# Two-layer modulated transformer trunk: attention, latent attention, pooling, Strassen feed-forward

A Trainium2 kernel in Tile, and a series of changes to it. Each change is traced through the code, then its result is given.

The kernel runs a two-layer trunk on data held with channels on the partitions, in two halves of 512 columns. Each operand of `mm3` is split from fp32 into an F32R high part and a remainder, and `mm3` makes one product from three matmuls. `Ffn` does the first four pairs of the up projection in `plain` and the other 18 in `strassen`, stores the activated pairs in the DRAM tile `z`, and `down` reads them back. While `strassen` runs, `between` builds layer 1's modulation on VectorE, and `defer` holds the closing `columns` matmuls back until the host-side clock kept by `spend` has passed their delay. Tile orders the engines from the order of the code, and the tiles of one tag share the slots of that tag.

## The inputs

The reference program's inputs, by name, type and shape:

~~~text
x: float32 [1, 1024, 1024]
c: float32 [1, 1024]
ada_w: float32 [2, 1024, 6144]
ada_b: float32 [2, 6144]
ln_mix_g: float32 [2, 1024]
ln_mix_b: float32 [2, 1024]
ln_ffn_g: float32 [2, 1024]
ln_ffn_b: float32 [2, 1024]
ev_w_in: float32 [1, 1024, 3656]
ev_conv_w: float32 [1, 3, 512]
ev_w_out: float32 [1, 1024, 1024]
od_w_in: float32 [1, 1024, 1184]
pool_w: float32 [1, 4, 128, 128]
pool_scale: float32 [1, 512]
q_norm_g: float32 [1, 384]
w_uq: float32 [1, 384, 768]
kv_norm_g: float32 [1, 256]
w_ukv: float32 [1, 256, 1024]
od_w_out: float32 [1, 1024, 1024]
ffn_w_up: float32 [2, 1024, 5632]
ffn_conv_w: float32 [2, 3, 5632]
ffn_w_down: float32 [2, 2816, 1024]
~~~

## The kernel

This version passes the check below. Parts that the changes do not touch are left out, as marked.

~~~python
import numpy as np
from contextlib import ExitStack
import concourse.bass as bass
import concourse.tile as tile
from concourse import mybir
from concourse._compat import with_exitstack
F32 = mybir.dt.float32
F32R = mybir.dt.float32r
I32 = mybir.dt.int32
BF16 = mybir.dt.bfloat16
AF = mybir.ActivationFunctionType
ALU = mybir.AluOpType
AX = mybir.AxisListType
PSUM = bass.MemoryType.PSUM
P = 128
D = 1024
S = 1024
KD = D // P
HALF = 512
DEPTH = 2
D_FF = 2816
NPAIR = D_FF // P
GRP = NPAIR // 2
ALPHA = (2 * DEPTH) ** 0.25
LN_EPS = 1e-5
RMS_EPS = 1e-6
TOPK = 256
BIG = 1e30
LOWEST = -3e38
NEGMASK = -float(2 ** 100)
NH = 8
AHEAD = 600
PAIRED = (0, 4, 1, 5, 2, 6, 3, 7)
PLAIN = 4
ZBUFS = 12
ZRAW = 8
def _tiles(w, cols):
    w = np.asarray(w)
    k = w.shape[0] // P
    return np.ascontiguousarray(
        w[:, cols].reshape(k, P, -1).transpose(1, 0, 2).reshape(P, -1)
    )
def _chan(v):
    v = np.asarray(v)
    return np.ascontiguousarray(v.reshape(-1, P).T)
# ... lines 46 to 175 left out
def trunk(ctx, tc, t, out):
    nc = tc.nc
    V, A, G, T = nc.vector, nc.scalar, nc.gpsimd, nc.tensor
    def pool(name, bufs=1, side="left", space=None):
        if space is not None:
            return tc.tile_pool(name=name, bufs=bufs, space=space, reuse_waits="tile")
        return tc.tile_pool(name=name, bufs=bufs, side=side, reuse_waits="tile")
# ... lines 183 to 185 left out
    dram = ctx.enter_context(tc.tile_pool(name="dram", bufs=1, space=bass.MemoryType.DRAM))
# ... lines 187 to 189 left out
    def spend(us):
        clock[0] += us
    def defer(delay, fn):
        later.append((clock[0] + delay, len(later), fn))
        later.sort(key=lambda e: e[0])
    def tick():
        while later and later[0][0] <= clock[0]:
            later.pop(0)[2]()
    def drain():
        while later:
            later.pop(0)[2]()
    def load(dst, src, eng=None):
        (eng or nc.sync).dma_start(dst, src)
    def const(name, shape, dt=F32, src=None):
        c = cpool.tile(shape, dt, name=name)
        load(c, t[src or name])
        return c
    def bank(name):
        return mm.tile([P, HALF], F32, tag="mm", name=name)
    aux = [None]
    def bank2(name):
        return aux[0].tile([P, S], F32, tag="s", name=name)
    def bank_aux(name):
        return aux[0].tile([P, HALF], F32, tag="aux", name=name)
    def half(hf):
        return slice(hf * HALF, (hf + 1) * HALF)
    def split(hi, lo, src, lo_eng="dve"):
        A.copy(hi, src)
        (V if lo_eng == "dve" else G).tensor_tensor(lo, src, hi.bitcast(F32), ALU.subtract)
    def fetch(src, name):
        raw = wpool.tile([P, 1024], F32, tag="raw", name=f"raw_{name}", bufs=2)
        load(raw[:, : src.shape[-1]], src)
        return raw
    def divide(raw, n, name, lo_eng="dve"):
        hi = wpool.tile([P, 1024], F32R, tag="whi", name=f"whi_{name}")
        lo = wpool.tile([P, 1024], F32R, tag="wlo", name=f"wlo_{name}")
        split(hi[:, :n], lo[:, :n], raw[:, :n], lo_eng=lo_eng)
        return hi[:, :n], lo[:, :n]
    def weights(src, name, lo_eng="dve"):
        raw = fetch(src, name)
        with tc.high_priority(offset=AHEAD):
            return divide(raw, src.shape[-1], name, lo_eng)
    def mm3(ps, w, x, start, stop, more=False):
        (wh, wl), (xh, xl) = w, x
        T.matmul(ps, lhsT=wh, rhs=xh, start=start, stop=False, skip_group_check=more)
        T.matmul(ps, lhsT=wh, rhs=xl, start=False, stop=False, skip_group_check=more)
        T.matmul(ps, lhsT=wl, rhs=xh, start=False, stop=stop, skip_group_check=more)
        spend(3 * max(ps.shape[-1], 60) / 2400.0)
    def project(ps, w, m, xs):
        n = len(xs)
        for k in range(n):
            o = slice(k * m, (k + 1) * m)
            mm3(ps, (w[0][:, o], w[1][:, o]), xs[k], k == 0, k == n - 1)
        tick()
    ident = const("ident", [P, P], src="c_id")
    ones_d = cpool.tile([P, P], F32, name="ones_d")
    V.memset(ones_d, 1.0 / D)
    ones = wpool.tile([P, 1024], F32, tag="raw", name="ones", bufs=2)[:, :2]
    V.memset(ones, 1.0)
    ones_r = cpool.tile([P, 2], F32R, name="ones_r")
    V.tensor_copy(ones_r, ones)
    cT = wpool.tile([P, 1024], F32, tag="raw", name="cT", bufs=2)[:, :KD]
# ... lines 252 to 254 left out
    cond = cpool.tile([P, KD], F32, name="cond")
    A.activation(cond, cT, AF.Silu)
    eps_ln = cpool.tile([P, 1], F32, name="eps_ln")
    V.memset(eps_ln, LN_EPS)
    eps_rms = cpool.tile([P, 1], F32, name="eps_rms")
    V.memset(eps_rms, RMS_EPS)
    mod = [cpool.tile([P, 6, KD], F32, name=f"mod{l}") for l in range(DEPTH)]
    def columns(hi, lo, n):
        ps = bank("cs")
        for j in range(n):
            for x in (hi, lo):
                T.matmul(
                    ps[:, 2 * j : 2 * j + 2],
                    lhsT=x[:, j * P : (j + 1) * P],
                    rhs=ones_r,
                    start=x is hi,
                    stop=x is lo,
                )
        spend(0.06 * n)
        return ps[:, : 2 * n].rearrange("p (a b) -> p a b", b=2)[:, :, 0]
    def set_mod(l, part, c0, c1, ps):
        o = l * 48 + part * 8
        m_ = mod[l][:, part, c0:c1]
        V.tensor_tensor(m_, ps, ada_b[:, o + c0 : o + c1], ALU.add)
        if part % 3:
            V.tensor_scalar(m_, m_, 1.0, None, ALU.add)
    def modulation(tp, l, part, c, delay, bufs=1, raws=6):
        if l:
            acc = bank_aux("mod_acc")
        else:
            acc = tp.tile([P, HALF], F32, tag="mod_acc", name="mod_acc", bufs=bufs)
        for k in range(KD):
            raw = tp.tile([P, HALF], F32, tag="mod_raw", name="mod_raw", bufs=raws)
            load(raw, t["ada_w"][l, part, c, k])
            if k == 0:
                V.tensor_scalar(acc, raw, cond[:, 0:1], None, ALU.mult)
            else:
                V.scalar_tensor_tensor(acc, raw, cond[:, k : k + 1], acc, ALU.mult, ALU.add)
        hi = tp.tile([P, HALF], F32R, tag="mod_hi", name="mod_hi", bufs=bufs)
        lo = tp.tile([P, HALF], F32R, tag="mod_lo", name="mod_lo", bufs=bufs)
        split(hi, lo, acc)
        defer(delay, lambda: set_mod(l, part, 4 * c, 4 * c + 4, columns(hi, lo, 4)))
    def lnp(which, l):
        o = (which * DEPTH + l) * 8
        return ln[:, o : o + 8]
    def affine(name, l, mix, ml, mp):
        g, b = (lnp(0, l), lnp(1, l)) if mix else (lnp(2, l), lnp(3, l))
        f = cpool.tile([P, 4, KD], F32, tag="affine", name=name, bufs=2)
# ... lines 303 to 308 left out
    xa_dram = dram.tile([2, KD, P, HALF], F32, name="xa_dram")
    class Stream:
        def __init__(self, name, norm=True):
            self.s = ExitStack()
            hp = self.s.enter_context(pool(f"h_{name}", side="right"))
            self.t = [hp.tile([P, 2, KD, HALF], F32R, name=f"h_{name}_{i}") for i in range(2)]
            self.name, self.n = name, ExitStack()
            if norm:
                self.open_norm("0")
        def open_norm(self, e):
            self.r = self.n.enter_context(pool(f"r{e}_{self.name}", bufs=10, side="right"))
            self.tmp = self.n.enter_context(pool(f"ln{e}_{self.name}", bufs=2, side="right"))
        def xs(self, hf):
            return [(self.t[hf][:, 0, k], self.t[hf][:, 1, k]) for k in range(KD)]
        def close_norm(self):
            self.n.close()
        def close(self):
            self.n.close()
            self.s.close()
    class Norm:
        def __init__(self, st, hf, gate, first=False):
            self.st, self.hf, self.gate, self.first = st, hf, gate, first
            self.r = [None] * KD
            self.acc = st.tmp.tile([P, HALF], F32, tag="acc", name="ln_acc")
        def residual(self, dt, ps):
            xa = self.st.tmp.tile([P, HALF], F32, tag="xa", name="xa")
            if self.first:
                load(xa, t["xT"][dt, :, half(self.hf)])
                G.tensor_scalar(xa, xa, ALPHA, 0.0, ALU.mult, ALU.add)
            else:
                load(xa, xa_dram[self.hf, dt])
            self.r[dt] = self.st.r.tile([P, HALF], F32, tag="r", name="r")
            self.gated(dt, ps, xa)
        def more(self, dt, ps):
            self.gated(dt, ps, self.r[dt])
        def gated(self, dt, ps, x):
            with tc.high_priority(offset=AHEAD):
                V.scalar_tensor_tensor(
                    self.r[dt], ps, self.gate[:, dt : dt + 1], x, ALU.mult, ALU.add
                )
        def add(self, dt):
            if dt == 1:
                G.tensor_tensor(self.acc, self.r[0], self.r[1], ALU.add)
            elif dt > 1:
                G.tensor_tensor(self.acc, self.acc, self.r[dt], ALU.add)
        def finish(self, f, h, dst=None, keep=False):
            self.f, self.h, self.dst, self.keep = f, h, dst, keep
            defer(3.0, self.mean)
        def mean(self):
# ... lines 358 to 361 left out
            acc = [tmp.tile([P, HALF], F32, tag=f"sq{e}", name="ln_sq", bufs=1) for e in range(2)]
            for dt in range(KD):
# ... lines 364 to 367 left out
                else:
                    sq = tmp.tile([P, HALF], F32, tag="sq", name="sq")
# ... lines 370 to 373 left out
        def var(self):
# ... lines 375 to 379 left out
            rstd = tmp.tile([P, HALF], F32, tag="acc", name="rstd")
            A.activation(rstd, var, AF.Sqrt, bias=eps_ln)
            V.reciprocal(rstd, rstd)
            for dt in PAIRED:
                V.tensor_tensor(r[dt], r[dt], rstd, ALU.mult)
                xo = tmp.tile([P, HALF], F32, tag="xo", name="xo")
# ... lines 386 to 392 left out
                h32 = r[dt] if self.keep else tmp.tile([P, HALF], F32, tag="h32", name="h32")
# ... lines 394 to 397 left out
    class Early:
        def __init__(self, wsrc, k0, gate, first, ysplit, pool):
            self.pool = pool
            self.wsrc, self.k0, self.gate, self.first, self.ysplit = wsrc, k0, gate, first, ysplit
            self.steps = [(0, dt) for dt in range(KD)]
            self.loaded, self.ready = [], []
        def fetch(self):
            if not self.steps:
                return
            hf, dt = self.steps.pop(0)
            raw = self.pool.tile([P, 1024], F32, tag="raw", name=f"raw_{self.wsrc}_e", bufs=2)
            load(raw[:, :HALF], t[self.wsrc][dt][:, self.k0 * P : (self.k0 + 4) * P])
            load(raw[:, HALF:], t["xT"][dt, :, half(hf)] if self.first else xa_dram[hf, dt])
            self.loaded.append((hf, dt, raw))
        def prepare(self):
            if not self.loaded:
                return
            hf, dt, raw = self.loaded.pop(0)
            hi = wpool.tile([P, 1024], F32R, tag="whi", name=f"whi_{self.wsrc}_e")
            lo = wpool.tile([P, 1024], F32R, tag="wlo", name=f"wlo_{self.wsrc}_e")
            split(hi[:, :HALF], lo[:, :HALF], raw[:, :HALF])
            if self.first:
                G.tensor_scalar(raw[:, HALF:], raw[:, HALF:], ALPHA, 0.0, ALU.mult, ALU.add)
            self.ready.append((hf, dt, raw, hi, lo))
        def product(self):
            if self.ready:
                hf, dt, raw, hi, lo = self.ready[0]
                self.ps = bank("early")
                project(self.ps, (hi, lo), P, self.xs)
        def store(self):
            if self.ready:
                hf, dt, raw, hi, lo = self.ready.pop(0)
                xa, ps = raw[:, HALF:], self.ps
                V.scalar_tensor_tensor(xa, ps, self.gate[:, dt : dt + 1], xa, ALU.mult, ALU.add)
                load(xa_dram[hf, dt], xa)
        def stages(self):
            self.fetch()
            yield
            yield
            while self.loaded or self.ready:
                if self.loaded[0][1] == 0:
                    self.xs = []
# ... lines 440 to 448 left out
    def out_proj(st, wsrc, k0, ysplit, gate, f, first):
        for hf in range(2):
            ks = range(8) if hf else range(k0, k0 + 4)
            xs = ysplit(hf, ks)
            nm = Norm(st, hf, gate, first and hf)
            for dt in range(KD):
                src = t[wsrc][dt][:, ks[0] * P : (ks[-1] + 1) * P]
                w = weights(src, f"{wsrc}_{hf}_{dt}", lo_eng="pool" if hf else "dve")
                ps = bank("oproj")
                project(ps, w, P, xs)
                nm.residual(dt, ps)
                nm.add(dt)
            nm.finish(f, st, keep=hf == 1)
            st.kept = nm.r
    class Ffn:
        def __init__(self, l, st, gate, f, dst, between):
            self.l, self.st, self.gate, self.f, self.dst = l, st, gate, f, dst
            self.between = between
            self.z = dram.tile([NPAIR, P, S], F32, name=f"z{l}")
            with ExitStack() as s:
                self.bp = s.enter_context(pool(f"blk{l}"))
                self.taps = self.bp.tile([P, 2 * NPAIR, 3], F32, name=f"taps{l}")
                load(self.taps, t["ffn_conv"][l])
                self.t2, self.t3, self.t4 = (
                    self.bp.tile([P, 2, 4, HALF], F32R, name=f"t{e}_{l}") for e in (2, 3, 4)
                )
                with ExitStack() as u:
                    self.cv = u.enter_context(pool(f"cv{l}", bufs=2))
                    self.plain()
                    st.close_norm()
# ... lines 479 to 481 left out
            with ExitStack() as s:
                st.open_norm("1")
                self.zp = s.enter_context(pool(f"zp{l}"))
                self.down()
        def activate(self, pr, hf, us):
            y = []
            for n, (c, u) in enumerate(zip((pr, NPAIR + pr), us)):
                y.append(self.cv.tile([P, HALF], F32, tag=f"cv{n}", name="cv"))
                A.activation(y[n], u[:, 0:HALF], AF.Copy, scale=self.taps[:, c, 0:1])
                for k in (1, 2):
                    V.scalar_tensor_tensor(
                        y[n], u[:, k : k + HALF], self.taps[:, c, k : k + 1], y[n],
                        ALU.mult, ALU.add,
                    )
            A.activation(y[1], y[1], AF.Silu)
            V.tensor_tensor(y[0], y[0], y[1], ALU.mult)
            return lambda eng=None: load(self.z[pr, :, half(hf)], y[0], eng)
        def plain(self):
            l, st = self.l, self.st
            with ExitStack() as s:
                tmp = s.enter_context(pool(f"plain{l}"))
                self.stores = []
                halo = tmp.tile([P, 2 * PLAIN, 2], F32, name=f"halo{l}")
                V.memset(halo, 0.0)
                for hf in range(2):
                    xs = st.xs(hf)
                    if hf:
                        self.sums()
                    for pr in range(PLAIN):
                        last = hf and pr == PLAIN - 1
                        w, ps = [], []
                        for n in range(2):
                            c = pr + n * NPAIR
                            w.append(weights(t["w_up"][l, c], f"up{l}_{hf}_{c}", "pool" if hf else "dve"))
                            ps.append(bank("up"))
                            if not last:
                                self.part(ps[n], w[n], xs, PAIRED if hf else range(KD))
                        if last:
                            for ks in (range(4), range(4, 8)):
                                for n in range(2):
                                    self.part(ps[n], w[n], xs, ks)
                                if ks[0] == 0:
                                    self.first_sum()
                        us = []
                        for n in range(2):
                            u = tmp.tile([P, HALF + 2], F32, tag="u", name="u", bufs=3)
                            V.tensor_copy(u[:, 0:2], halo[:, 2 * pr + n])
                            A.copy(u[:, 2:], ps[n])
                            if hf == 0:
                                V.tensor_copy(halo[:, 2 * pr + n], u[:, HALF:])
                            us.append(u)
                        store = self.activate(pr, hf, us)
                        if hf == 0:
                            store()
                        else:
                            self.stores.append(store)
        def part(self, ps, w, xs, ks):
            for n, k in enumerate(ks):
                o = slice(k * P, (k + 1) * P)
                mm3(
                    ps, (w[0][:, o], w[1][:, o]), xs[k],
                    n == 0 and k == 0, n == len(ks) - 1 and k == KD - 1,
                )
            tick()
        def sums(self):
            st = self.st
            self.t1 = []
            for k in range(4):
                b11, b21 = (st.tmp.tile([P, HALF], F32, tag="h32", name="blk") for _ in range(2))
# ... lines 551 to 554 left out
                t1 = st.tmp.tile([P, HALF], F32, tag=("xa", "acc")[k // 2], name="t1")
# ... lines 556 to 559 left out
                for dst, src in ((self.t2, b22), (self.t3, b12), (self.t4, b21)):
                    split(dst[:, 0, k], dst[:, 1, k], src, "pool" if dst is self.t4 else "dve")
                self.t1.append(t1)
        def first_sum(self):
            b = self.st.t[1]
            for k in range(4):
                split(b[:, 0, k], b[:, 1, k], self.t1[k])
        def room(self):
            tmp = self.tmp
            tmp.tile([P, 1024], F32, tag="rawg", name="room", bufs=2)
            tmp.tile([P, HALF], F32R, tag="wh", name="room", bufs=4)
            tmp.tile([P, HALF], F32R, tag="mod_hi", name="room", bufs=1)
            tmp.tile([P, HALF], F32, tag="s", name="room", bufs=2)
            tmp.tile([P, S + 2], F32, tag="u0", name="room", bufs=2)
            tmp.tile([P, S + 2], F32, tag="u1", name="room", bufs=2)
        def fetch(self, n):
            if n < NPAIR:
                with tc.high_priority(offset=AHEAD):
                    v = fetch(t["w_up"][self.l, n], f"upv{self.l}_{n}")
                    if n == PLAIN:
                        g = fetch(t["w_up"][self.l, NPAIR + n], f"upg{self.l}_{n}")
                    else:
                        g = self.tmp.tile([P, 1024], F32, tag="rawg", name="rawg", bufs=2)
                        load(g, t["w_up"][self.l, NPAIR + n])
                self.raw = v, g
        def prepare(self, n):
            if n == NPAIR:
                return
            (v, g), tmp = self.raw, self.tmp
            def small(src, name):
                hi, lo = (
                    tmp.tile([P, HALF], F32R, tag=f"w{e}", name=f"w{e}", bufs=4) for e in "hl"
                )
                split(hi, lo, src)
                return hi, lo
            c0, c1 = slice(0, HALF), slice(HALF, 2 * HALF)
            with tc.high_priority(offset=AHEAD):
                s1, s2 = (tmp.tile([P, HALF], F32, tag="s", name="s", bufs=2) for _ in range(2))
# ... lines 598 to 600 left out
                hi = wpool.tile([P, 1024], F32R, tag="whi", name=f"whi_ups{self.l}_{n}")
                lo = wpool.tile([P, 1024], F32R, tag="wlo", name=f"wlo_ups{self.l}_{n}")
                split(hi[:, c0], lo[:, c0], s2)
                split(hi[:, c1], lo[:, c1], s1)
                G.tensor_tensor(g[:, c0], v[:, c0], g[:, c0], ALU.subtract)
                G.tensor_tensor(v[:, c1], v[:, c1], s2, ALU.subtract)
# ... lines 607 to 612 left out
        def strassen(self):
            l, st, tmp = self.l, self.st, self.tmp
            t2, t3, t4 = ([(x[:, 0, k], x[:, 1, k]) for k in range(4)] for x in (self.t2, self.t3, self.t4))
# ... lines 616 to 618 left out
            def product(ps, w, b, start):
# ... lines 620 to 625 left out
                tick()
            def out(dst, ps, add=False):
                with tc.high_priority(offset=AHEAD):
                    if add:
                        V.tensor_tensor(dst, ps, dst, ALU.add)
                    else:
                        A.copy(dst, ps)
            def inputs():
                return [tmp.tile([P, S + 2], F32, tag=f"u{n}", name="u", bufs=2) for n in range(2)]
            self.room()
            u = inputs()
            self.fetch(PLAIN)
            self.prepare(PLAIN)
            self.fetch(PLAIN + 1)
            for store in self.stores:
                store()
            prev = None
            def finish_gate(prev):
                x, z, w, u, pr = prev
                product(x, w["a22"], t4, False)
                out(u[1][:, first], x)
            def finish_value(prev):
                x, z, w, u, pr = prev
                product(z, w["s4"], b22, False)
                out(u[0][:, second], z, True)
                for hf in range(2):
                    self.activate(pr, hf, [e[:, hf * HALF : (hf + 1) * HALF + 2] for e in u])()
            for n in range(PLAIN, NPAIR):
                w = self.w
                u = u if n == PLAIN else inputs()
                x = self.fx.tile([P, HALF], F32, tag="x", name="up")
                product(x, w["a11"], b11, True)
# ... lines 658 to 663 left out
                if prev:
                    finish_gate(prev)
                product(x, w["s2"], t2, False)
                out(u[0][:, second], x)
                self.prepare(n + 1)
# ... lines 669 to 672 left out
                product(z, w["s1"], t1, True)
                product(x, w["s3"], t3, False)
                out(u[1][:, second], x)
                out(u[1][:, second], z, True)
                prev = x, z, w, u, n
                if self.between is not None:
                    self.between(tmp, n - PLAIN)
            finish_gate(prev)
            finish_value(prev)
            drain()
        def activations(self, k, hf):
            raw = self.zp.tile([P, HALF], F32, tag="zraw", name="zraw", bufs=ZRAW)
            hi, lo = (
                self.zp.tile([P, HALF], F32R, tag=f"z{e}", name=f"z{e}", bufs=ZBUFS) for e in "hl"
            )
            with tc.high_priority(offset=AHEAD):
                load(raw, self.z[k, :, half(hf)])
                split(hi, lo, raw)
            return hi, lo
        def down(self):
            l, st = self.l, self.st
            for hf in range(2):
                nm = Norm(st, hf, self.gate)
                for grp in range(2):
                    gx = [self.activations(grp * GRP + k, hf) for k in range(GRP)]
                    for dt in range(KD):
                        wd = t["w_dn"][l, grp, dt]
                        wa = weights(wd[:, : 6 * P], f"dna{l}_{hf}_{grp}_{dt}")
                        wb = weights(wd[:, 6 * P :], f"dnb{l}_{hf}_{grp}_{dt}")
                        ps = bank("dn")
                        for k in range(GRP):
                            w, o = (wa, k) if k < 6 else (wb, k - 6)
                            o = slice(o * P, (o + 1) * P)
                            mm3(ps, (w[0][:, o], w[1][:, o]), gx[k], k == 0, k == GRP - 1)
                        if grp == 0:
                            nm.residual(dt, ps)
                        else:
                            nm.more(dt, ps)
                            nm.add(dt)
                        tick()
                last = self.dst is not None
                nm.finish(self.f(), None if last else st, self.dst)
    def ffn(l, st, gate, f, dst, between=None):
        Ffn(l, st, gate, f, dst, between)
    class Unit:
        def __init__(self, tmp, psum, i, scores_fn, peak_fn, weigh_fn, v_fn, out_fn):
            self.tmp, self.psum, self.i, self.w = tmp, psum, i, (i + 1) * P
            self.scores_fn, self.peak_fn, self.weigh_fn = scores_fn, peak_fn, weigh_fn
            self.v_fn, self.out_fn = v_fn, out_fn
        def scores(self):
            n = S if self.i >= 4 else HALF
            self.ps = self.psum.tile([P, n], F32, tag=f"s{n}", name="s", bufs=1)
            self.scores_fn(self.ps)
        def peak(self):
            tmp = self.tmp
            if self.i >= 4:
                self.pr = tmp.tile([P, S], F32, tag="prb", name="prb", bufs=2)
            else:
                self.pr = tmp.tile([P, HALF], F32, tag="prs", name="prs", bufs=2)
            self.mx = tmp.tile([P, 1], F32, tag="mx", name="mx", bufs=4)
            self.peak_fn(self.ps[:, : self.w], self.pr[:, : self.w], self.mx)
        def weigh(self):
            self.ss = self.tmp.tile([P, 1], F32, tag="ss", name="ss", bufs=4)
            self.weigh_fn(self.ps[:, : self.w], self.pr[:, : self.w], self.mx, self.ss)
        def invert(self):
            self.rs = self.tmp.tile([P, 1], F32, tag="rs", name="rs", bufs=4)
            V.reciprocal(self.rs, self.ss)
        def normalise(self):
            pr = self.pr[:, : self.w]
            G.tensor_scalar(pr, pr, self.rs, 0.0, ALU.mult, ALU.add)
        def transpose(self):
            self.pt = []
            for c in range(0, self.i + 1, 4):
                m = min(4, self.i + 1 - c)
                pt = bank("pt")
                for j in range(m):
# ... lines 749 to 753 left out
        def evacuate(self):
            for c, pt in enumerate(self.pt):
                n = pt.shape[-1]
                ph = self.tmp.tile([P, HALF], F32R, tag="ph", name="ph", bufs=3)
                pl = self.tmp.tile([P, HALF], F32R, tag="pl", name="pl", bufs=3)
                split(ph[:, :n], pl[:, :n], pt)
                self.pt[c] = (ph, pl)
        def values(self):
            self.yps = self.psum.tile([P, P], F32, tag="y", name="yps", bufs=1)
# ... lines 763 to 770 left out
        def put(self):
            self.out_fn(self.yps[:64])
    def pipeline(units, tasks):
        n = len(units)
        E = mybir.EngineType
# ... lines 776 to 779 left out
                def run(lag, stage):
                    if 0 <= k - lag < n:
                        getattr(units[k - lag], stage)()
# ... lines 783 to 795 left out
    def scores(ps, i, qhl, khl, rows):
        qc = slice(i * P, (i + 1) * P)
        w = (i + 1) * P
        for c in range(0, w, HALF):
# ... lines 800 to 806 left out
            )
    def stack(dst, src, c, scale=None):
        for n in range(2):
            own, rest = slice(64 * n, 64 * n + 64), slice(64 - 64 * n, 128 - 64 * n)
            A.copy(dst[n][own, c], src[own])
            V.tensor_tensor(dst[n][rest, c], src[own], dst[n][own, c].bitcast(F32), ALU.subtract)
    def scores2(ps, i, q, kh, kl, rows):
        qc = slice(i * P, (i + 1) * P)
        w = (i + 1) * P
        for c in range(0, w, HALF):
            e = min(c + HALF, w)
            T.matmul(ps[:, c:e], lhsT=q[:, qc], rhs=kh[:, c:e], start=True, stop=False)
            T.matmul(ps[:, c:e], lhsT=q[rows, qc], rhs=kl[rows, c:e], start=False, stop=True)
            spend(2 * max(e - c, 256) / 2400.0)
# ... lines 821 to 824 left out
    dd = [None, None] + [evp.tile([P, (i + 1) * P], F32, name=f"dd{i}") for i in range(2, 8)]
    dtab = evp.tile([P, S], F32, name="dtab")
    qs = evp.tile([P, 4], F32, name="qs")
    evs = ExitStack()
    evsp = evs.enter_context(pool("evs", side="right"))
    lim = evsp.tile([P, 12], F32, name="lim")
    bits = evsp.tile([P, 31, 6], I32, name="bits")
    ctap = evsp.tile([P, 4, 3], F32, name="ctap")
# ... lines 833 to 838 left out
    kih = ip.tile([P, S], F32R, name="kih")
    kil = ip.tile([P, S], F32R, name="kil")
    wiT = ip.tile([P, S], F32, name="wiT")
    wi = ip.tile([P, 8, 8], F32, name="wi")
    qi = ip.tile([P, 8, S], F32R, name="qi")
    def start_load(k):
        raw = tmp0.tile([P, KD, 2 * P], F32, tag="ada0", name="ada0")
        load(raw, t["ada_0"][k])
        x = tmp.tile([P, S], F32, tag="rl", name="x")
        load(x, t["xT"][k], A)
        acc = tmp0.tile([P, 2 * P], F32, tag="acc0", name="acc0", bufs=2)
# ... lines 850 to 852 left out
        hi = tmp0.tile([P, 2 * P], F32R, tag="hi0", name="hi0", bufs=2)
        lo = tmp0.tile([P, 2 * P], F32R, tag="lo0", name="lo0", bufs=2)
        split(hi, lo, acc)
        return x, hi, lo
    def start_mod(k, x, hi, lo):
        ps = columns(hi, lo, 2)
        for part in range(2):
            set_mod(0, part, k, k + 1, ps[:, part : part + 1])
        A.activation(x, x, AF.Identity, bias=mod[0][:, 0, k : k + 1], scale=mod[0][:, 1, k : k + 1])
        for hf in range(2):
            split(h.t[hf][:, 0, k], h.t[hf][:, 1, k], x[:, half(hf)], "pool")
# ... lines 864 to 925 left out
    for i in range(7, 1, -1):
# ... lines 927 to 929 left out
        for hd in range(8):
# ... lines 931 to 934 left out
            rl = tmp.tile([P, S], F32, tag="rl", name="rl")
# ... lines 936 to 948 left out
    eq = tk.tile([P, S], F32, name="eq")
    pre = tk.tile([P, S], F32, name="pre")
    junk = [x.bitcast(BF16)[:, o : o + S] for x in (eq, pre) for o in (0, S)]
    turn = [0]
    def count(cnt, d, w, thr, op):
        turn[0] += 1
        V.tensor_scalar(junk[turn[0] % 4][:, :w], d, thr, 0.0, op, ALU.add, accum_out=cnt)
    class Rows:
        def __init__(self, b0):
            def small(n, dt=F32):
                return tk.tile([P, 3], dt, name=f"{n}{b0}")
            self.cnt = [tk.tile([P, 1], F32, name=f"cnt{b0}_{j}") for j in range(3)]
# ... lines 961 to 965 left out
        def exclude(self, j):
            _, d, w = self.blk[j]
            V.memset(d[0:64, w - 64 : w], LOWEST)
        def gather(self):
            for j in range(3):
                V.tensor_copy(self.all[:, j : j + 1], self.cnt[j])
# ... lines 972 to 985 left out
        def propose(self, bit):
            b = bits[:, bit, self.b0 : self.b0 + 3]
            return [lambda: V.tensor_tensor(self.cand, self.tau, b, ALU.bitwise_or)]
        def counts(self):
            c = self.cand.bitcast(F32)
            return [
                lambda j=j, d=d, w=w: count(self.cnt[j], d, w, c[:, j : j + 1], ALU.is_ge)
                for j, d, w in self.blk
            ]
        def decide(self):
            return [
                lambda j=j: V.tensor_tensor(
                    self.ok[:, j : j + 1], self.cnt[j], self.kk[:, j : j + 1], ALU.is_ge
                )
                for j in range(3)
            ] + [lambda: V.copy_predicated(self.tau, self.ok, self.cand)]
# ... lines 1002 to 1048 left out
    q32 = evq.tile([P, 4, S], F32, name="q32")
    yb = evq.tile([P, 4, S], F32, name="yb")
    evkv = ExitStack()
    evk = evkv.enter_context(pool("evk"))
    k32 = evk.tile([P, 4, S], F32, name="k32")
    v32 = evk.tile([P, 8, 4 * P], F32, name="v32")
    with prj:
# ... lines 1056 to 1073 left out
        for m in range(4):
            w = weights(t["w_ev"][4 + m], f"v{m}", lo_eng="pool")
            for hf in range(2):
                ps = bank("v")
                project(ps, w, P, h.xs(hf))
                vt = tmp.tile([P, HALF], F32, tag="vt", name="vt")
                A.copy(vt, ps)
                defer(2.0, lambda vt=vt, m=m, hf=hf: to_rows(vt, m, hf))
        for m in range(4):
# ... lines 1083 to 1086 left out
            for hf in range(2):
                ps = bank("cg")
                project(ps, wc, P, h.xs(hf))
                cg = tmp.tile([P, HALF], F32, tag="cg", name="cg")
# ... lines 1091 to 1093 left out
                xb = tmp.tile([P, HALF], F32, tag="xb", name="xb")
                A.copy(xb, ps)
                u = tmp.tile([P, HALF + 2], F32, tag="cx", name="cx", bufs=2)
# ... lines 1097 to 1116 left out
    with ExitStack() as s:
# ... lines 1118 to 1121 left out
        def prepare(m):
            shapes = (("q", [P, S]), ("k", [P, S]), ("v", [P, 8, P]))
            for nm, shape in shapes:
                pairs[m, nm] = tuple(
                    pp.tile(shape, F32R, tag=nm + e, name=nm + e) for e in "hl"
                )
            for hf in range(2):
                c, r = half(hf), slice(4 * hf, 4 * hf + 4)
                for nm, o in (("q", c), ("k", c), ("v", r)):
# ... lines 1131 to 1133 left out
                    hi, lo = pairs[m, nm]
                    split(hi[:, o], lo[:, o], src)
                    if m:
                        yield
        def unit(m, i, n):
# ... lines 1139 to 1141 left out
            def peak(ps, pr, mx):
                V.tensor_tensor_reduce(
                    out=pr, in0=ps, in1=dd[i] if i >= 2 else dtab[:, S - w :],
                    scale=-slope, scalar=-LOWEST, op0=ALU.add, op1=ALU.min, accum_out=mx,
                )
            def weigh(ps, pr, mx, ss):
                A.activation(pr, pr, AF.Exp, bias=mx, scale=-1.0, accum_out=ss)
# ... lines 1149 to 1157 left out
        for m in range(4):
            if m:
                tasks.append((16 * m - 8, prepare(m)))
            units += [unit(m, 11 - i if m and i > 3 else i, n) for i, n in order]
        ysp = s.enter_context(pool("ybs")).tile([P, 2, 4, HALF], F32R, name="ybs")
        def ysplit(hf, xs):
            for k in range(4):
                split(ysp[:, 0, k], ysp[:, 1, k], yb[:, k, half(hf)], lo_eng="pool")
                xs.append((ysp[:, 0, k], ysp[:, 1, k]))
                yield
        early = Early("w_evo", 4, mod[0][:, 2], True, ysplit, wpool)
        for _ in prepare(0):
            pass
        pipeline(units, tasks + [(4, early.stages())])
        drain()
    ev.close()
    evkv.close()
# ... lines 1175 to 1178 left out
    with ExitStack() as s:
        yp = s.enter_context(pool("ysp"))
        def ysplit(hf, ks):
            xs = []
            for k in ks:
                y = yp.tile([P, 2, HALF], F32R, tag="y", name=f"y_{hf}", bufs=8)
                split(y[:, 0], y[:, 1], (ya if k < 4 else yb)[:, k % 4, half(hf)])
                xs.append((y[:, 0], y[:, 1]))
            return xs
        out_proj(h, "w_evo", 0, ysplit, mod[0][:, 2], fm[0], True)
    evy.close()
    def between(tp, n):
        m = NPAIR - PLAIN - 2
        for o in range(12 * n // m, min(12 * (n + 1) // m, 12)):
            modulation(tp, 1, o // 2, o % 2, 22.0, raws=2)
    def after_mix():
        if ff[0] is None:
            ff[0] = affine("ff0", 0, False, 1, 0)
        return ff[0]
    ffn(0, h, mod[0][:, 5], after_mix, None, between)
    od = ExitStack()
    odp = od.enter_context(pool("od"))
    rope = odp.tile([P, S], F32, name="rope")
    load(rope, t["c_rope"])
    icnt = odp.tile([P, 4, 16], F32, name="icnt")
    load(icnt, t["c_cnt"].rearrange("p (a b) -> p a b", b=16))
    pws = odp.tile([P, 4], F32, name="pws")
    load(pws, t["pool_s"])
    latg = odp.tile([P, 5], F32, name="latg")
    load(latg, t["lat_g"])
    mask = odp.tile([1, 192], F32R, name="mask")
    ones_lat = odp.tile([P, 2, P], F32, name="ones_lat")
    V.memset(ones_lat[:, 0], 1.0 / 384)
    V.memset(ones_lat[:, 1], 1.0 / 256)
    lat = odp.tile([P, 2, 5, S], F32R, name="lat")
    yc = dram.tile([2, 4, P, HALF], F32, name="yc_dram")
    yd = dram.tile([2, 4, P, HALF], F32, name="yd_dram")
    kr = dram.tile([2, 32, S], F32R, name="kr_dram")
    def rotate(dst, ps, a0, rtab0, c, tmp, tag1, tag2):
        t1 = tmp.tile([P, HALF], F32, tag=tag1, name="rot1", bufs=2)
        t2 = tmp.tile([P, HALF], F32, tag=tag2, name="rot2", bufs=1)
        V.tensor_tensor(t1[64:96], ps[a0 : a0 + 32], rope[rtab0 : rtab0 + 32, c], ALU.mult)
        V.tensor_tensor(
            t2[64:96], ps[a0 + 32 : a0 + 64], rope[rtab0 + 32 : rtab0 + 64, c], ALU.mult
        )
        V.tensor_tensor(dst, t1[64:96], t2[64:96], ALU.add)
    with ExitStack() as s:
        tmp = s.enter_context(pool("odprj", bufs=1))
        mraw = tmp.tile([1, 192], F32, tag="pu", name="mraw")
        load(mraw, t["c_mask"])
        V.tensor_copy(mask, mraw)
        edge = tmp.tile([P, 4, 16], F32, name="edge")
        V.memset(edge, 0.0)
        def latents(hf, z, acc, n, mi, lo):
            ps = bank("ms")
            T.matmul(ps, lhsT=ones_lat[:, mi], rhs=acc, start=True, stop=True)
            spend(0.85)
            rstd = tmp.tile([P, HALF], F32, tag="zrstd", name="zrstd")
            A.activation(rstd, ps, AF.Sqrt, bias=eps_rms)
            V.reciprocal(rstd, rstd)
            for m in range(n):
                V.scalar_tensor_tensor(
                    z[m], z[m], latg[:, lo + m : lo + m + 1], rstd, ALU.mult, ALU.mult
                )
                split(lat[:, 0, lo + m, half(hf)], lat[:, 1, lo + m, half(hf)], z[m])
        def mix(hf, m, ph, pl):
            w = weights(t["pool_w"][m], f"pool{hf}_{m}")
            ps = bank("pool")
            project(ps, w, P, [(ph, pl)])
            yt = tmp.tile([P, HALF], F32, tag="zsq", name="yt")
            A.mul(yt, ps, pws[:, m : m + 1])
            load(yc[hf, m], yt)
        for hf in range(2):
            c = half(hf)
            xs = h.xs(hf)
            for base, n, mi, lo in ((4, 3, 0, 0), (7, 2, 1, 3)):
                z = []
                acc = tmp.tile([P, HALF], F32, tag="zacc", name="zacc", bufs=2)
                for m in range(n):
# ... lines 1258 to 1260 left out
                    z.append(h.r.tile([P, HALF], F32, tag="r", name="z"))
                    with tc.high_priority(offset=AHEAD):
# ... lines 1263 to 1265 left out
                        else:
                            sq = tmp.tile([P, HALF], F32, tag="zsq", name="zsq")
# ... lines 1268 to 1275 left out
            kr32 = tmp.tile([P, HALF], F32, tag="zacc", name="kr32", bufs=2)
            rotate(kr32[64:96], ps, 0, 0, c, tmp, "zacc", "zsq")
            krh = tmp.tile([P, HALF], F32R, tag="pdh", name="krh")
            krl = tmp.tile([P, HALF], F32R, tag="pdl", name="krl")
# ... lines 1280 to 1282 left out
            for m in range(4):
# ... lines 1284 to 1286 left out
                u = tmp.tile([P, 16 + HALF], F32, tag="pu", name="pu")
# ... lines 1288 to 1292 left out
                for e in range(m + 1):
                    sh = 1 << e
                    a = 16 - (2 << m) + (2 << e)
                    n_ = tmp.tile([P, 16 + HALF], F32, tag=f"pw{e % 2}", name="pw")
                    V.tensor_tensor(n_[:, a:], s_[:, a:], s_[:, a - sh : 16 + HALF - sh], ALU.add)
                    s_ = n_
                pd = tmp.tile([P, HALF], F32, tag="zacc", name="pd", bufs=2)
# ... lines 1300 to 1309 left out
                ph = h.r.tile([P, HALF], F32R, tag="r", name="pdh")
                pl = h.r.tile([P, HALF], F32R, tag="r", name="pdl")
# ... lines 1312 to 1316 left out
    with ExitStack() as s:
# ... lines 1318 to 1322 left out
        v32 = vp.tile([P, 8, HALF], F32, name="mv32")
        kk_, qq_, vv_ = {}, {}, {}
        def prepare_k(m):
            kh = [pp.tile([P, S], F32R, tag="kh", name="kh", bufs=3) for _ in range(2)]
            kl = [pp.tile([P, S], F32R, tag="kl", name="kl", bufs=3) for _ in range(2)]
# ... lines 1328 to 1344 left out
        def prepare_q(hd):
            raw = fetch(t["w_uq"][hd], f"uq{hd}")
            qh = pp.tile([P, S], F32R, tag="qh", name="qh")
            ql = pp.tile([P, S], F32R, tag="ql", name="ql")
# ... lines 1349 to 1354 left out
            for hf in range(2):
# ... lines 1356 to 1359 left out
                qt = tmp.tile([P, HALF], F32, tag="q32", name="qt")
# ... lines 1361 to 1366 left out
        def prepare_v(hd):
            vh = pp.tile([P, 8, 64], F32R, tag="vh", name="vh")
            vl = pp.tile([P, 8, 64], F32R, tag="vl", name="vl")
            vv_[hd] = (vh, vl)
            split(vh, vl, v32[:, :, 64 * hd : 64 * hd + 64], lo_eng="pool")
            yield
        def at_once(g):
            for _ in g:
                pass
        def unit(hd, i):
            w_ = (i + 1) * P
            m, n = hd // 2, hd % 2
            def sc(ps):
                scores(ps, i, qq_[hd], kk_[hd], slice(0, 96))
                T.matmul(
                    ps[:, w_ - 64 : w_], lhsT=mask[:, 0:128], rhs=mask[:, 128:192],
                    start=False, stop=True, skip_group_check=True,
                )
            def peak(ps, pr, mx):
                V.tensor_reduce(mx, ps, AX.X, ALU.max, negate=True)
            def weigh(ps, pr, mx, ss):
                A.activation(pr, ps, AF.Exp, bias=mx, accum_out=ss)
            def put(ps):
                y = tmp.tile([64, P], F32, tag="yo", name="yo")
                A.copy(y, ps)
                c = (i % 4) * P
                load(yd[i // 4, m, 64 * n : 64 * n + 64, c : c + P], y)
# ... lines 1394 to 1416 left out
        ysp = ycp.tile([P, 2, 4, HALF], F32R, name="ycs")
        def ysplit(hf, xs):
            for k in range(4):
                src = ycp.tile([P, HALF], F32, tag="ycl", name="ycl")
# ... lines 1421 to 1432 left out
    with ExitStack() as s:
        yp = s.enter_context(pool("ysp2"))
        def ysplit2(hf, ks):
            xs = []
            for k in ks:
                src = yp.tile([P, HALF], F32, tag="ydl", name="ydl", bufs=6)
                load(src, yc[hf, k] if k < 4 else yd[hf, k - 4])
                y = yp.tile([P, 2, HALF], F32R, tag="y", name=f"yo_{hf}", bufs=12)
# ... lines 1441 to 1444 left out
    last = cpool.tile([P, 4, KD], F32, tag="affine", name="last", bufs=2)
# ... lines 1446 to 1451 left out
def build(nc, arrays):
    t = {
        k: nc.dram_tensor(f"in_{k}", v.shape, mybir.dt.from_np(v.dtype), kind="ExternalInput").ap()
        for k, v in arrays.items()
    }
    out = nc.dram_tensor("out_xT", (KD, P, S), F32, kind="ExternalOutput").ap()
    with tile.TileContext(nc) as tc:
        trunk(tc, t, out)
# ... lines 1460 to 1469 left out
~~~

## The check

Each version is built for the chip and then run in the instruction-level simulator with its race detector on. The run must end, and the outputs must be finite and agree with the reference within bounds. A version can fail by a data race (a PSUM bank conflict among them), a semaphore race, a deadlock, NaN or inf, wrong values, a read of memory that it has not written, or a refusal by the build. The simulator fills memory that was never written with NaN and refuses most reads of bytes that still belong to an earlier tile. Tile gives a tile its slot at its first write; tiles of one tag take their slots in the order in which the code first writes them, while other ready work may be reordered; a deadlock over slots is found when the kernel is built.

## Change 1, to the kernel above

~~~diff
--- before.py
+++ after.py
@@ -679,7 +679,6 @@
                     self.between(tmp, n - PLAIN)
             finish_gate(prev)
             finish_value(prev)
-            drain()
         def activations(self, k, hf):
             raw = self.zp.tile([P, HALF], F32, tag="zraw", name="zraw", bufs=ZRAW)
             hi, lo = (
@@ -1188,8 +1187,8 @@
         out_proj(h, "w_evo", 0, ysplit, mod[0][:, 2], fm[0], True)
     evy.close()
     def between(tp, n):
-        m = NPAIR - PLAIN - 2
-        for o in range(12 * n // m, min(12 * (n + 1) // m, 12)):
+        m = NPAIR - PLAIN
+        for o in range(12 * n // m, 12 * (n + 1) // m):
             modulation(tp, 1, o // 2, o % 2, 22.0, raws=2)
     def after_mix():
         if ff[0] is None:
~~~

The change deletes the `drain()` that ends `strassen` and spreads the layer-1 `modulation` calls of `between` over all `NPAIR - PLAIN` steps instead of two fewer. Two things are to be checked: whether every deferred `columns(hi, lo, 4)` is issued while `mod_hi` and `mod_lo` still own their bytes in the `up{l}` pool, and whether every `set_mod` into `mod[1]` precedes the `affine` call in `after_mix`.

`between` starts its last `modulation` at n = 17, where 12 * 17 // 18 is 11, and its `columns` is due 22.0 µs later. Only `finish_gate(prev)` and `finish_value(prev)` follow: two products of four blocks, at `mm3`'s 3 * 512 / 2400 = 0.64 µs a block, make 5.12. A `dt` step of `down` adds 11 * 0.64 = 7.04, so the tick of dt 2 issues it, after `up0` has closed.

`zp0` needs 64 KB against 56.5 for `blk0` and `cv0`, so it reaches into `up0`, which is not free until `columns` has read `hi` and `lo`; z tiles wait for that. Dt 0's products then cannot finish and keep `whi` of `dna` and `dnb`; `dna` of dt 1 takes a third. The SBUF page's 208 KB, less 64 for `h`, 108.5 for `blk0`, `cv0` and `up0`, and 8 for `raw`, holds at most three `whi` and `wlo` pairs. Dt 2's `dn` bank stays unwritten; `cs` follows it in tag `mm`, so `columns` never runs.

The second place holds: `set_mod` comes in group 0, `self.f()` after group 1.

Verdict: it deadlocks.

Result: the version deadlocked.

~~~text
DeadlockException: Deadlock detected!
Tile last_18545 (needed by I-18546, InstTensorCopy from kernel.py::1445) is waiting for a slot of tag 'affine' of pool 'const' (bufs=2); all of that tag's slots are held by ff0_12104, fm1_17882.
Tile whi_dnb0_0_0_1_11302 (needed by I-11304, InstTensorCopy from kernel.py::217) is waiting for a slot of tag 'whi' of pool 'w' (bufs=3); all of that tag's slots are held by whi_dna0_0_0_0_11246, whi_dna0_0_0_1_11296, whi_dnb0_0_0_0_11252.
Tile raw_dnb0_0_0_2_11350 (needed by I-11351, InstDMACopy from kernel.py::202) is waiting for a slot of tag 'raw' of pool 'w' (bufs=2); all of that tag's slots are held by raw_dna0_0_0_2_11344, raw_dnb0_0_0_1_11300.
If the tiles on a line above must be live at the same time, raise bufs= for their tag or give some of them another tag.
  line 1464, in kernel: build(nc, arrays)
[cut]
~~~

## Change 2, to the kernel above

~~~diff
--- before.py
+++ after.py
@@ -279,10 +279,7 @@
         if part % 3:
             V.tensor_scalar(m_, m_, 1.0, None, ALU.add)
     def modulation(tp, l, part, c, delay, bufs=1, raws=6):
-        if l:
-            acc = bank_aux("mod_acc")
-        else:
-            acc = tp.tile([P, HALF], F32, tag="mod_acc", name="mod_acc", bufs=bufs)
+        acc = tp.tile([P, HALF], F32, tag="mod_acc", name="mod_acc", bufs=bufs)
         for k in range(KD):
             raw = tp.tile([P, HALF], F32, tag="mod_raw", name="mod_raw", bufs=raws)
             load(raw, t["ada_w"][l, part, c, k])
@@ -291,7 +288,7 @@
             else:
                 V.scalar_tensor_tensor(acc, raw, cond[:, k : k + 1], acc, ALU.mult, ALU.add)
         hi = tp.tile([P, HALF], F32R, tag="mod_hi", name="mod_hi", bufs=bufs)
-        lo = tp.tile([P, HALF], F32R, tag="mod_lo", name="mod_lo", bufs=bufs)
+        lo = tp.tile([P, HALF], F32R, tag="mod_raw", name="mod_lo", bufs=raws)
         split(hi, lo, acc)
         defer(delay, lambda: set_mod(l, part, 4 * c, 4 * c + 4, columns(hi, lo, 4)))
     def lnp(which, l):
@@ -1188,8 +1185,8 @@
         out_proj(h, "w_evo", 0, ysplit, mod[0][:, 2], fm[0], True)
     evy.close()
     def between(tp, n):
-        m = NPAIR - PLAIN - 2
-        for o in range(12 * n // m, min(12 * (n + 1) // m, 12)):
+        m = NPAIR - PLAIN
+        for o in range(12 * n // m, 12 * (n + 1) // m):
             modulation(tp, 1, o // 2, o % 2, 22.0, raws=2)
     def after_mix():
         if ff[0] is None:
~~~

The change accumulates every `modulation` in an SBUF `mod_acc` tile, puts `lo` under the `mod_raw` tag, and spreads the calls of `between` over all `NPAIR - PLAIN` steps. Two things are to be checked: whether two `mod_raw` slots serve the raw loads and a `lo` held for its deferred `columns` without a cyclic wait, and whether `drain()` issues the last `columns` before the `up{l}` pool closes.

With `raws=2`, each `modulation` passes eight raws and then `lo` through two `mod_raw` slots. `lo` keeps one until its `columns`. The other is free once the k = 7 `scalar_tensor_tensor` has read its raw, and the next call's eight raws pass through it one at a time. The next `hi` has one `mod_hi` slot, so it waits for the earlier `columns`. The next `lo` is written after that `hi`, and by then raw 7's slot is free.

The single `mod_acc` slot waits only for the earlier `split`. Every one of these waits points to an earlier `modulation`, and `columns` needs only its own `hi` and `lo`, `ones_r`, and a bank behind earlier `cs` banks and product banks; the products read no modulation tile. No circle forms.

The last call now falls at n = 17, since 12 * 17 // 18 is 11, with a delay of 22.0 µs. Two products follow, 2 * 4 * 0.64 = 5.12 µs, so `tick` leaves it queued. `drain()` pops `later` whatever the clock says, and it stands inside `strassen`, before `u` closes `up0`.

Verdict: it passes the check.

Result: the version passed the check.

## Change 3, on top of change 2

~~~diff
--- before.py
+++ after.py
@@ -676,7 +676,6 @@
                     self.between(tmp, n - PLAIN)
             finish_gate(prev)
             finish_value(prev)
-            drain()
         def activations(self, k, hf):
             raw = self.zp.tile([P, HALF], F32, tag="zraw", name="zraw", bufs=ZRAW)
             hi, lo = (
~~~

The change deletes the `drain()` at the end of `strassen`, leaving callbacks still queued there to later calls of `tick`. Two things are to be checked: whether every `set_mod` into `mod[1]` is issued before `affine` reads it through `after_mix`, and whether the last `modulation`'s `columns` reads `hi` and `lo` before the `up{l}` pool closes and `zp{l}` tiles take their bytes.

`set_mod` runs in the callback of `columns`, and `after_mix` calls `affine` through `self.f()`, behind both groups of `down`. The last `modulation` comes at n = 17 with a delay of 22.0 µs. `finish_gate` and `finish_value` add 2 * 4 * 0.64 = 5.12, and each `dt` step of `down` adds 11 * 0.64 = 7.04, so the tick of dt 2 in group 0 issues the callback. It precedes `affine`.

That tick lies behind the closing of `up0`. `zp0` takes 16 + 24 + 24 = 64 KB where `blk0` and `cv0` had 56.5, so it reaches into `up0`. `up0` is not free until `columns` has read `hi` and `lo`, and z tiles must wait for that.

Dt 0's products need those z tiles, so `dna` and `dnb` of dt 0 keep their `whi` slots and `dna` of dt 1 takes the third. No fourth exists: 27.5 of 208 KB remain beside `h`, `raw`, `blk0`, `cv0` and `up0`, at 8 KB a pair with `wlo`. Dt 2 gets no weights, its `dn` bank is never written, and `cs`, next in `mm`, stays behind it. `columns` waits for itself.

Verdict: it deadlocks.

Result: the version deadlocked.

~~~text
DeadlockException: Deadlock detected!
Tile last_18545 (needed by I-18546, InstTensorCopy from kernel.py::1442) is waiting for a slot of tag 'affine' of pool 'const' (bufs=2); all of that tag's slots are held by ff0_12104, fm1_17882.
Tile whi_dnb0_0_0_1_11302 (needed by I-11304, InstTensorCopy from kernel.py::217) is waiting for a slot of tag 'whi' of pool 'w' (bufs=3); all of that tag's slots are held by whi_dna0_0_0_0_11246, whi_dna0_0_0_1_11296, whi_dnb0_0_0_0_11252.
Tile raw_dnb0_0_0_2_11350 (needed by I-11351, InstDMACopy from kernel.py::202) is waiting for a slot of tag 'raw' of pool 'w' (bufs=2); all of that tag's slots are held by raw_dna0_0_0_2_11344, raw_dnb0_0_0_1_11300.
If the tiles on a line above must be live at the same time, raise bufs= for their tag or give some of them another tag.
  line 1461, in kernel: build(nc, arrays)
[cut]
~~~

## Change 4, to the kernel above

~~~diff
--- before.py
+++ after.py
@@ -32,8 +32,6 @@
 AHEAD = 600
 PAIRED = (0, 4, 1, 5, 2, 6, 3, 7)
 PLAIN = 4
-ZBUFS = 12
-ZRAW = 8
 def _tiles(w, cols):
     w = np.asarray(w)
     k = w.shape[0] // P
@@ -466,23 +464,21 @@
             self.between = between
             self.z = dram.tile([NPAIR, P, S], F32, name=f"z{l}")
             with ExitStack() as s:
-                self.bp = s.enter_context(pool(f"blk{l}"))
-                self.taps = self.bp.tile([P, 2 * NPAIR, 3], F32, name=f"taps{l}")
+                self.bp = s.enter_context(pool(f"blk{l}", bufs=12))
+                self.taps = self.bp.tile([P, 2 * NPAIR, 3], F32, name=f"taps{l}", bufs=1)
                 load(self.taps, t["ffn_conv"][l])
-                self.t2, self.t3, self.t4 = (
-                    self.bp.tile([P, 2, 4, HALF], F32R, name=f"t{e}_{l}") for e in (2, 3, 4)
-                )
+                self.t2, self.t3, self.t4 = ([self.block(e) for _ in range(4)] for e in "234")
+                self.cv = s.enter_context(pool(f"cv{l}", bufs=2))
+                self.plain()
+                st.close_norm()
                 with ExitStack() as u:
-                    self.cv = u.enter_context(pool(f"cv{l}", bufs=2))
-                    self.plain()
-                    st.close_norm()
                     self.tmp = u.enter_context(pool(f"up{l}"))
                     self.fx = u.enter_context(pool(f"fx{l}", bufs=2, space=PSUM))
                     self.strassen()
-            with ExitStack() as s:
                 st.open_norm("1")
-                self.zp = s.enter_context(pool(f"zp{l}"))
                 self.down()
+        def block(self, name):
+            return self.bp.tile([P, 2, HALF], F32R, tag="b", name=f"t{name}")
         def activate(self, pr, hf, us):
             y = []
             for n, (c, u) in enumerate(zip((pr, NPAIR + pr), us)):
@@ -558,7 +554,8 @@
                 V.tensor_tensor(b22, b22, t1, ALU.subtract)
                 G.tensor_tensor(b21, b21, b22, ALU.subtract)
                 for dst, src in ((self.t2, b22), (self.t3, b12), (self.t4, b21)):
-                    split(dst[:, 0, k], dst[:, 1, k], src, "pool" if dst is self.t4 else "dve")
+                    x = dst[k]
+                    split(x[:, 0], x[:, 1], src, "pool" if dst is self.t4 else "dve")
                 self.t1.append(t1)
         def first_sum(self):
             b = self.st.t[1]
@@ -612,7 +609,7 @@
             }
         def strassen(self):
             l, st, tmp = self.l, self.st, self.tmp
-            t2, t3, t4 = ([(x[:, 0, k], x[:, 1, k]) for k in range(4)] for x in (self.t2, self.t3, self.t4))
+            t2, t3, t4 = ([(x[:, 0], x[:, 1]) for x in y] for y in (self.t2, self.t3, self.t4))
             b11, b21 = st.xs(0)[:4], st.xs(0)[4:]
             t1, b22 = st.xs(1)[:4], st.xs(1)[4:]
             first, second = slice(2, HALF + 2), slice(HALF + 2, S + 2)
@@ -677,18 +674,29 @@
                 prev = x, z, w, u, n
                 if self.between is not None:
                     self.between(tmp, n - PLAIN)
+            self.ready = []
+            for k in range(0, 8, 2):
+                self.early(k)
             finish_gate(prev)
+            for k in range(8, GRP, 2):
+                self.early(k)
             finish_value(prev)
             drain()
         def activations(self, k, hf):
-            raw = self.zp.tile([P, HALF], F32, tag="zraw", name="zraw", bufs=ZRAW)
-            hi, lo = (
-                self.zp.tile([P, HALF], F32R, tag=f"z{e}", name=f"z{e}", bufs=ZBUFS) for e in "hl"
-            )
+            if self.ready:
+                return self.ready.pop(0)
+            raw = self.cv.tile([P, HALF], F32, tag=f"cv{k % 2}", name="zraw")
+            return self.activation(raw, k, hf)
+        def early(self, k):
+            raw = self.tmp.tile([P, 1024], F32, tag="rawg", name="zraw", bufs=2)
+            for e in range(k, min(k + 2, GRP)):
+                self.ready.append(self.activation(raw[:, half(e - k)], e, 0))
+        def activation(self, raw, k, hf):
+            x = self.block("z")
             with tc.high_priority(offset=AHEAD):
                 load(raw, self.z[k, :, half(hf)])
-                split(hi, lo, raw)
-            return hi, lo
+                split(x[:, 0], x[:, 1], raw)
+            return x[:, 0], x[:, 1]
         def down(self):
             l, st = self.l, self.st
             for hf in range(2):
~~~

The change puts `t2`, `t3`, `t4` and the split `z` activations in one twelve-slot tag `b`, keeps `cv` open through `down`, and prepares the first `GRP` activations inside `strassen`. Two things are to be checked: whether each `z` block can take a `b` slot after its old block's last product, `finish_gate` included, without a cyclic wait, and whether each load in `early` follows that pair's store to `self.z`.

Tag `b` has twelve slots, and four blocks each of `t2`, `t3` and `t4` fill them. At pair 21 the loop's `product(x, w["s2"], t2, False)` and `product(x, w["s3"], t3, False)` are the last readers of `t2` and `t3`. The four calls of `early` before `finish_gate` write z blocks 0 to 7, which is eight blocks for those eight slots. `finish_gate` then reads `t4`, and blocks 8 to 10 come after it in the code and need three of its four slots. `finish_value` multiplies by `b22`, a part of `st.t[1]`, and reads no `b` block. Every z block waits for products already traced and for a `rawg` slot that earlier reads free, and none of those products waits for a z block.

`early` reads pairs 0 to 10 of half 0. `plain` calls `store()` at once when `hf == 0`, which covers pairs 0 to 3. `prev` holds one pair, and the calls behind the loop serve pair 21, so pairs 4 to 10 were stored in the loop. Those stores precede the loads in the code, and Tile makes a read wait for an earlier write. `down` pops the eleven in order.

Verdict: it passes the check.

Result: the version passed the check.

## Change 5, on top of change 2

~~~diff
--- before.py
+++ after.py
@@ -676,7 +676,6 @@
                     self.between(tmp, n - PLAIN)
             finish_gate(prev)
             finish_value(prev)
-            drain()
         def activations(self, k, hf):
             raw = self.zp.tile([P, HALF], F32, tag="zraw", name="zraw", bufs=ZRAW)
             hi, lo = (
@@ -1185,8 +1184,8 @@
         out_proj(h, "w_evo", 0, ysplit, mod[0][:, 2], fm[0], True)
     evy.close()
     def between(tp, n):
-        m = NPAIR - PLAIN
-        for o in range(12 * n // m, 12 * (n + 1) // m):
+        m = NPAIR - PLAIN - 2
+        for o in range(12 * n // m, min(12 * (n + 1) // m, 12)):
             modulation(tp, 1, o // 2, o % 2, 22.0, raws=2)
     def after_mix():
         if ff[0] is None:
~~~

The change deletes the `drain()` at the end of `strassen` and has `between` finish its `modulation` calls two steps before the loop ends. Two things are to be checked: whether two `mod_raw` slots serve the raw loads and a `lo` awaiting `columns` without a cyclic wait, and whether the calls of `tick` issue the last deferred `columns(hi, lo, 4)` before the `up{l}` pool closes.

`between` makes at most one call a step, as 12 * (n + 1) // 16 exceeds 12 * n // 16 by at most one. `lo` holds one of two `mod_raw` slots until its `columns`. The next call's raws go singly through the other, each let go by the `tensor_scalar` or `scalar_tensor_tensor` that reads it. The next `lo` follows its `hi`, and that `hi` waits for the one `mod_hi` slot, held until the earlier `columns`. `columns` itself waits for no later `modulation`, so the chain runs back and ends.

The last call is o = 11 at n = 15, where 12 * 15 // 16 is 11; steps 16 and 17 make none. Its delay is 22.0 µs. Each of those two steps has at least five products: `a11`, `finish_gate`, `s2`, `s1` and `s3`. A product spans four blocks of 512 columns, 4 * 0.64 = 2.56 µs by the count in `mm3`, and ends in `tick()`. Ten products make 25.6 µs, so `columns(hi, lo, 4)` is issued before step 17 ends, inside `strassen` and with `up0` still open.

Verdict: it passes the check.

Result: the version passed the check.
